# A change to a kernel

A Trainium2 kernel in raw Bass. Each change is traced through the code before it is run; then its result is given, and at the end why.

## The inputs

From the reference program:

~~~python
D_MODEL = 1024
BATCH = 1
SEQ = 256
DEPTH = 2
GRID_W = 64
D_GROUP = 256
N_GROUPS = 4
D_MIX = N_GROUPS * D_GROUP
HEAD_DIM = 64
CONV_A_WIDTH = 31
CONV_B_WIDTH = 3
SWA_Q_HEADS = D_GROUP // HEAD_DIM
SWA_KV_HEADS = 2
SWA_WINDOW = 128
SWA_BLOCK = 128
NA_HEADS = D_GROUP // HEAD_DIM
NA_KH_MAX = 8
NA_KW = 16
ROPE_THETA = 10000.0
EPS = 1e-6
NEG_INF = -1e30
SPLIT_SIZES = (
    D_GROUP, D_GROUP, D_GROUP,
    D_GROUP, D_GROUP, D_GROUP, D_GROUP,
    SWA_Q_HEADS * HEAD_DIM, SWA_KV_HEADS * HEAD_DIM,
    SWA_KV_HEADS * HEAD_DIM, D_GROUP,
    NA_HEADS * HEAD_DIM, NA_HEADS * HEAD_DIM,
    NA_HEADS * HEAD_DIM, D_GROUP,
)
D_IN = sum(SPLIT_SIZES)
D_MIX_2 = D_MODEL
FOX_WIDTH = D_MIX_2 // 4
DIL_WIDTH = D_MIX_2 // 4
HGRN_WIDTH = D_MIX_2 // 2
FOX_HEADS = FOX_WIDTH // HEAD_DIM
DIL_HEADS = DIL_WIDTH // HEAD_DIM
HGRN_EXPAND = 128
HGRN_HEADS = HGRN_WIDTH // HGRN_EXPAND
HGRN_VDIM = HGRN_WIDTH // HGRN_HEADS
HGRN_FDIM = HGRN_HEADS * HGRN_EXPAND
def setup_inputs(seed=0):
    out = dict(first_inputs(seed))
    for name, value in second_inputs(seed + 1).items():
        if name != "x":
            out[name + "_2"] = value
    return out
def setup_inputs(seed=0):
    import zlib
    import numpy as np
    out = dict(_drawn_inputs(seed))
    spreads = {}
    factors = {'conv_a_b': 4.641,
     'ln_a_g': 3.039,
     'ln_a_b': 8.0,
     'swa_sink': 8.0,
     'na_rpb': 5.955,
     'ffn1_norm_2': 4.644,
     'mix_norm_2': 4.104,
     'hgrn_lower_bounds_2': 31.968,
     'hgrn_out_norm_2': 22.678,
     'ffn2_norm_2': 5.581,
     'final_norm_2': 8.283}
    for name, (base, spread) in spreads.items():
        noise = np.random.default_rng([zlib.crc32(name.encode()), seed]).standard_normal(out[name].shape)
        drawn = base * np.exp(spread * noise) if base else spread * noise
        out[name] = jnp.asarray(drawn.astype(out[name].dtype))
    for name, factor in factors.items():
        out[name] = (out[name] * factor).astype(out[name].dtype)
    return out
~~~

## The kernel

This version passes the check below. Parts that the changes do not touch are left out, as marked.

~~~python
from contextlib import ExitStack
import numpy as np
import concourse.bass as bass
from concourse import mybir
F32 = mybir.dt.float32
F32R = mybir.dt.float32r
I32 = mybir.dt.int32
ACT = mybir.ActivationFunctionType
ALU = mybir.AluOpType
P = 128
TOKENS = 256
D = 1024
NCOL = 512
FF = 2816
NFF = FF // 256
NFT = FF // P
EPS = 1e-6
NEG = -1e30
TPU = 2
NR = 5
NS = 6
# ... lines 22 to 44 left out
def constants():
# ... lines 46 to 58 left out
    mult = ((d >= 0) & (d <= 128)).astype(np.int64) + ((d >= 0) & (d % 4 == 0)) + ((d >= 0) & (d % 16 == 0))
# ... lines 60 to 69 left out
    put("negh", np.full((P, 16), -0.5))
# ... lines 71 to 97 left out
UNIT = TPU * NCOL
START = tuple(sum(TILES[p] for p, _ in PHASES[:n]) for n in range(len(PHASES) + 1))
NTILES = START[-1]
NUNITS = NTILES // TPU
SPLIT_UNITS = 3
FUSED = PHASES.index(("f1", 0))
# ... lines 104 to 109 stand in the diff
MISC = {
    "b1": ("sum", "gate", "cq", "ck", "dq", "dk", "sC0a", "sC0b", "sD0a", "sD0b", "tC00", "tC01", "vC0", "sC1a", "sC1b",
           "tD00", "tD01", "vD0", "sD1a", "sD1b", "tC10", "tC11", "vC1", "tD10", "tD11", "vD1", "yC", "yD", "conv",
           "bx", "yA", "bz"),
    "f": ("sum", "rbc"),
    "mix": ("lb0", "lb1", "ff", "sum", "cum", "qk0", "qk1", "qk2", "qk3", "fq0", "fq1", "fk0", "fk1",
# ... lines 116 to 120 left out
def bank_plan():
    plan, count, pair, turn = {}, [0] * 8, 0, 0
    def use(n, name, bank):
        plan[n, name] = bank, count[bank]
        count[bank] += 1
    for n, (kind, _) in enumerate(PHASES):
        for c in range(7 if kind in ("b1", "mix") else NFF):
            for t in range(2):
                use(n, ("in", c, t), 2 * pair + t)
# ... lines 130 to 135 stand in the diff
        if n == FUSED:
            names = names + ("gfx",)
# ... lines 138 to 144 stand in the diff
def pieces(u):
    return TPU * min(u, SPLIT_UNITS) + max(u - SPLIT_UNITS, 0)
def piece_of(tile):
    u, j = divmod(tile, TPU)
    return pieces(u) + (j if u < SPLIT_UNITS else 0) + 1
def level_view(ap, n):
    return ap.rearrange("p (b s i) -> p b s i", s=2, i=n)
APART = ((64, slice(0, 64)), (32, slice(0, 32)), (32, slice(64, 96)))
def apart_slot(n, keys):
    return slice(0, 64) if n == 64 else slice(64 + keys.start // 2, 96 + keys.start // 2)
def program(nc, x_in, w_in, par_in, cst_in, lev_in, msk_in, pos_in, rpb_in, lng_in, lnb_in, out):
    ctx = ExitStack()
    def sb(name, shape, dt=F32, where=None):
        return (where or ctx).enter_context(nc.sbuf_tensor("s_" + name, shape, dt))
# ... lines 159 to 171 stand in the diff
    msk = sb("msk", [P, 5, 64], I32)
    cosd = sb("cosd", [P, 2, 8])
    sind = sb("sind", [P, 2, 8])
    lbc = sb("lbc", [P, 2, 2, 4])
    ffw = sb("ffw", [P, 2 * 64 + 120], F32R)
# ... lines 177 to 185 left out
    pb = [ctx.enter_context(nc.psum_tensor(f"pb{b}", [P, NCOL], F32)) for b in range(8)]
    junk = sb("junk", [P, 2, P], mybir.dt.bfloat16)
    sq = sb("sq", [P, 2, NCOL])
    ssum = sb("ssum", [P, TOKENS])
    rbc = sb("rbc", [P, 2, TOKENS])
    arena = ExitStack()
    hh = sb("hh", [P, NFT, TOKENS], F32R, arena)
    hl = sb("hl", [P, NFT, TOKENS], F32R, arena)
# ... lines 194 to 266 left out
    sums_at = (ssum[:, :], rbc[:, 1, :])
# ... lines 268 to 278 left out
    ld_gain, ld_par, ld_cst, ld_first = sem("ld_gain"), sem("ld_par"), sem("ld_cst"), sem("ld_first")
    ld_x = [sem(f"ld_x{q}") for q in range(4)]
    ld_w = [sem(f"ld_w{i}") for i in range(NR)]
    ld_ln, ld_nab, ld_lev, ld_late, st_out = sem("ld_ln"), sem("ld_nab"), sem("ld_lev"), sem("ld_late"), sem("st_out")
    main_done = sem("main_done")
    filled = {b: sem(f"filled{b}") for b in range(4, 8)}
    emptied = [sem(f"emptied{b}") for b in range(8)]
# ... lines 286 to 291 stand in the diff
    pads_done, nab_done, sig_done, conv_done = sem("pads_done"), sem("nab_done"), sem("sig_done"), sem("conv_done")
    bn_done, lnr_done, affine_done, act_a_done = sem("bn_done"), sem("lnr_done"), sem("affine_done"), sem("act_a_done")
    ya_done, cv_done, dv_done, rope_done = sem("ya_done"), sem("cv_done"), sem("dv_done"), sem("rope_done")
    yh_done, gate_c_done, gate_d_done = sem("yh_done"), sem("gate_c_done"), sem("gate_d_done")
    bcx_done, bconv_done, bsilu_done, yb_done = sem("bcx_done"), sem("bconv_done"), sem("bsilu_done"), sem("yb_done")
    sink_done, den_done = sem("sink_done"), sem("den_done")
    low_s = {a: sem("low_s" + a) for a in "CDFL"}
    exp_s = {a: sem("exp_s" + a) for a in "CDFL"}
    rec_s = {a: sem("rec_s" + a) for a in "CDFL"}
    lb_step, lb_exp, lb_done = sem("lb_step"), sem("lb_exp"), sem("lb_done")
    ffw_high, ffw_done, turn_step, turn_sin = sem("ffw_high"), sem("ffw_done"), sem("turn_step"), sem("turn_sin")
    am_zero, ones_done = sem("am_zero"), sem("ones_done")
# ... lines 304 to 310 stand in the diff
        return 2 * tile + t + 1
    def projected(n, c, t):
        return half(START[n] + 8 * c + 7, t)
    def out_done(n, q):
        return half(START[n] + (88 + 11 * q + 10 if PHASES[n][0] in ("f1", "f2") else 56 + 8 + 2 * q + 1), 1)
    def bank(n, name):
        return plan[n, name][0]
    def psum(n, name):
        return pb[plan[n, name][0]]
    def full(n, name):
        b, before = plan[n, name]
        return filled[b], before + 1
    def fill(n, name):
        return filled[plan[n, name][0]], 1
    def gone(n, name):
        b, before = plan[n, name]
        return emptied[b], before + 1
# ... lines 328 to 335 left out
    def sum_count(n, kind):
        return sq_item(n, 2 if n == END else 3, kind) + 1
    def rms_count(n):
        return n + 1 + (6 if n >= FUSED else 0)
# ... lines 340 to 348 left out
    def flat(ap):
        return ap.rearrange("p a b -> p (a b)")
# ... lines 351 to 353 left out
        return TOKENS if a in "CD" else P * (t + 1)
# ... lines 355 to 361 left out
    def pe_program(pe):
        at = [0]
        def claim(n, name):
            b, before = plan[n, name]
            if before:
                pe.wait_ge(emptied[b], before)
            return pb[b]
        def project_tokens(n, tile, c, k):
            u, j = divmod(tile, TPU)
            s = u % NS
            hi, lo = (w[:, s, NCOL * j:NCOL * (j + 1)] for w in (wh, wl))
            if j == 0 or u < SPLIT_UNITS:
                pe.wait_ge(low_done, piece_of(tile))
            if c == 0:
                pe.wait_ge(xl_done, x_parts(n) + k + 1)
            for t in range(2):
                ts = slice(P * t, P * (t + 1))
                o = (claim(n, ("in", c, t)) if k == 0 else psum(n, ("in", c, t)))[:, :]
                pe.matmul(o, xh[:, k, ts], hi, start=k == 0, stop=False)
                pe.matmul(o, xh[:, k, ts], lo, start=False, stop=False)
                pe.matmul(o, xl[:, k, ts], hi, start=False, stop=k == 7).then_inc(main_done, 1)
        def project_features(n, tile, c, k):
            u, j = divmod(tile, TPU)
            s = u % NS
            if j == 0 or u < SPLIT_UNITS:
                pe.wait_ge(low_done, piece_of(tile))
            if c == 0:
                pe.wait_ge(xl_done, x_parts(n) + k + 1)
            for i in range(2):
                o2 = claim(n, ("in", c, i)) if k == 0 else psum(n, ("in", c, i))
                for v in range(2):
                    w = slice(NCOL * j + P * (2 * i + v), NCOL * j + P * (2 * i + v + 1))
                    o = o2[:, TOKENS * v:TOKENS * (v + 1)]
                    pe.matmul(o, wh[:, s, w], xh[:, k, :], start=k == v == 0, stop=False, skip_group_check=True)
                    pe.matmul(o, wh[:, s, w], xl[:, k, :], start=False, stop=False, skip_group_check=True)
                    r = pe.matmul(o, wl[:, s, w], xh[:, k, :], start=False, stop=k == 7, skip_group_check=True)
                r.then_inc(main_done, 1)
        def project_out(n, tile, q, pair, first, last):
            u, j = divmod(tile, TPU)
            s = u % NS
            if j == 0:
                pe.wait_ge(low_done, piece_of(tile))
            o2 = claim(n, ("out", q)) if first else psum(n, ("out", q))
            for m, (ah, al) in enumerate(pair):
                for v in range(2):
                    w = slice(NCOL * j + TOKENS * m + P * v, NCOL * j + TOKENS * m + P * (v + 1))
                    o = o2[:, TOKENS * v:TOKENS * (v + 1)]
                    pe.matmul(o, wh[:, s, w], ah, start=first and m == v == 0, stop=False, skip_group_check=True)
# ... lines 410 to 415 stand in the diff
            ks = Y_ORDER[kind][4 * g + 2 * m:4 * g + 2 * m + 2]
            if q == 0:
                if kind == "b1" and ks[0] == 2:
                    pe.wait_ge(yb_done, l + 1)
                elif kind == "b1":
                    pe.wait_ge(*gone(n, {0: "yA", 4: "yC", 6: "yD"}[ks[0]]))
                else:
                    pe.wait_ge(*gone(n, {0: "yF", 2: "yL", 4: "g0", 6: "g1"}[ks[0]]))
            parts = y1 if kind == "b1" else (y2r if ks[0] > 3 else y2)
            project_out(n, tile, q, [tuple(p[:, k % (8 if kind == "b1" else 4), :] for p in parts) for k in ks],
                        g == m == 0, g == m == 1)
        def out_of_feed(n, tile, i):
# ... lines 428 to 434 stand in the diff
                tile = at[0]
                i = tile - START[n]
                if kind in ("b1", "mix"):
                    if i < 56:
                        project_tokens(n, tile, i // 8, i % 8)
# ... lines 440 to 446 left out
        def turn(o, src, last):
            r = pe.transpose(o, src, ident)
            if last is not None:
                r.then_inc(*last)
        def norm_sums(n, kinds):
            ones = cview("ones", 2)
            pe.wait_ge(sum_done, sum_count(n, kinds - 1))
            o = claim(n, "sum")
            if n == 0:
                pe.wait_ge(ld_cst, 16)
            for kind in range(kinds):
                for t in range(2):
                    c = 4 * kind + 2 * t
                    r = pe.matmul(o[:, c:c + 2], sums_at[kind][:, P * t:P * (t + 1)], ones, start=c == 0, stop=n != END,
                                  skip_group_check=True)
            if n != END:
                r.then_inc(*fill(n, "sum"))
        def spread(n, name, row, ready):
            pe.wait_ge(rms_step, ready)
            o = claim(n, name)
            for t in range(2):
                turn(o[:, P * t:P * (t + 1)], rs[:, row, t:t + 1].to_broadcast([P, P]), fill(n, name) if t else None)
        def score(n, a, t, q_of, k_of):
            nk = keys_of(a, t)
            for h in range(4):
                if h < 2:
                    claim(n, f"s{a}{t}" + "ab"[h])
# ... lines 474 to 476 left out
        def turn_weights(n, a, t):
# ... lines 478 to 480 left out
            for kt in range(keys_of(a, t) // P):
                name = f"t{a}{t}{kt}"
                o = claim(n, name)
                for h in range(4):
                    turn(o[:, P * h:P * (h + 1)], s[:, h, P * kt:P * (kt + 1)], fill(n, name) if h == 3 else None)
        def weigh(n, a, t, value):
# ... lines 487 to 489 left out
            o = claim(n, f"v{a}{t}")
# ... lines 491 to 495 left out
        def turn_block(n, name, src, count=2):
            o = claim(n, name)
# ... lines 498 to 579 left out
        def mixers2(n):
# ... lines 581 to 594 left out
            def levels(h, t):
                ex = exs[h % 2][:, t, :, :]
                lev0 = 1 - t
                pe.wait_ge(exk_done, exk_count(l, h, t))
# ... lines 599 to 741 left out
            for t in range(2):
                o = claim(n, f"o{t}")
# ... lines 744 to 756 left out
        for n, (kind, _) in enumerate(PHASES):
            if kind == "b1":
                mixers1(n)
            elif kind == "mix":
                mixers2(n)
# ... lines 762 to 774 stand in the diff
            return act.activation(o, src, ACT.Copy, scale=scale)
        def split(n, upto):
            while at[0] < min(START[n] // TPU + upto, NUNITS):
                u = at[0]
                r, s, parts = u % NR, u % NS, TPU if u < SPLIT_UNITS else 1
                w = UNIT // parts
                if u >= NS:
                    act.wait_ge(main_done, 2 * TPU * (u - NS + 1))
                for c in range(parts):
# ... lines 784 to 787 left out
                    copy(wh[:, s, w * c:w * (c + 1)], wraw[:, r, w * c:w * (c + 1)]).then_inc(high_done, 1)
                at[0] += 1
        def input_high(n, q):
            if n == 0:
                act.wait_ge(ld_x[q], 16)
# ... lines 793 to 796 left out
                act.wait_ge(gfg_done, 1)
            for k in (2 * q, 2 * q + 1):
                copy(xh[:, k, :], x[:, k, :], gain_of(n, k)).then_inc(xh_done, 1)
        def squares(n, q):
            for kind in range(kinds_of(n)):
                item = sq_item(n, q, kind)
# ... lines 803 to 808 stand in the diff
        def next_input(n, at_units):
            for q in range(4):
                split(n, at_units[q])
                if n + 1 < END:
# ... lines 813 to 822 stand in the diff
            st = at_of(a).stat
            for h in range(4):
                if h < 2:
                    act.wait_ge(low_s[a], low_count(l, t, h))
                else:
                    act.wait_ge(*gone(n, f"s{a}{t}" + "ab"[h % 2]))
                s = at_of(a).s[:, slot, h, 0:nk]
                act.activation(s, s, ACT.Exp, bias=st[:, slot, 0, h:h + 1], scale=-1.0,
# ... lines 831 to 834 left out
        def turned_weights(n, a, t, kt, before):
            name = f"t{a}{t}{kt}"
            act.wait_ge(*full(n, name))
            if before:
                act.wait_ge(*full(n, before))
            copy(at_of(a).pt[:, kt, :, :].rearrange("p h q -> p (h q)"), psum(n, name)[:, :]).then_inc(*empty(n, name))
        def y_high(n, name, parts, k):
            act.wait_ge(*full(n, name))
            copy(flat(parts[0][:, k:k + 2, :]), psum(n, name)[:, :]).then_inc(yh_done, 1)
        def mixers1(n):
            l = PHASES[n][1]
            r = lambda t: rs[:, NORM[n], t:t + 1]
            split(n, 9 if l else 11)
            act.wait_ge(rs_done, n + 1)
            for t in range(2):
                act.wait_ge(main_done, projected(n, 0, t))
                act.activation(ha[:, t, :], psum(n, ("in", 0, t))[:, 256:512], ACT.Sigmoid, scale=r(t)).then_inc(sig_done, 1)
            def padded():
                act.wait_ge(*full(n, "gate"))
                copy(hp[:, :, 15:271], psum(n, "gate")[:, :].rearrange("p (c t) -> p c t", c=2)).then_inc(*empty(n, "gate"))
            def window_values():
                for t in range(2):
                    act.wait_ge(main_done, projected(n, 1, t))
                    copy(cv[:, t, :], psum(n, ("in", 1, t))[:, 384:512], r(t)).then_inc(cv_done, 1)
# ... lines 859 to 868 left out
            act.wait_ge(*full(n, "cq"))
            copy(flat(cqt[:, :, :]), psum(n, "cq")[:, :]).then_inc(*empty(n, "cq"))
            split(n, 17)
            for t in range(2):
                act.wait_ge(main_done, projected(n, 2, t))
                o = psum(n, ("in", 2, t))
                copy(dqk[:, t, 0:256], o[:, 0:256], rs8[:, NORM[n], t:t + 1])
                copy(dqk[:, t, 256:512], o[:, 256:512], r(t)).then_inc(*empty(n, ("in", 2, t)))
            split(n, 18)
            act.wait_ge(*full(n, "dq"))
            copy(flat(dqt[:, :, :]), psum(n, "dq")[:, :]).then_inc(*empty(n, "dq"))
            act.wait_ge(*full(n, "dk"))
            copy(flat(dkt[:, :, :]), psum(n, "dk")[:, :]).then_inc(*empty(n, "dk"))
# ... lines 882 to 888 left out
            for t in range(2):
                act.wait_ge(main_done, projected(n, 3, t))
                copy(dv[:, t, :], psum(n, ("in", 3, t))[:, 0:256], r(t)).then_inc(dv_done, 1)
            for t in range(2):
                act.activation(az[:, t, :], psum(n, ("in", 3, t))[:, 256:512], ACT.Silu, scale=r(t)).then_inc(
# ... lines 894 to 909 left out
            for t in range(2):
                act.wait_ge(main_done, projected(n, 4, t))
                act.activation(cdz[:, t, :], psum(n, ("in", 4, t))[:, :], ACT.Silu, scale=r(t)).then_inc(
# ... lines 913 to 923 left out
            for t in range(2):
                act.wait_ge(main_done, projected(n, 5, t))
                copy(bcx[:, t, :], psum(n, ("in", 5, t))[:, 0:256], r(t)).then_inc(bcx_done, 1)
# ... lines 927 to 929 left out
            act.wait_ge(*full(n, "bx"))
            copy(bp[:, :, 1:257], psum(n, "bx")[:, :].rearrange("p (c t) -> p c t", c=2)).then_inc(*empty(n, "bx"))
# ... lines 932 to 935 left out
            for t in range(2):
                act.wait_ge(main_done, projected(n, 6, t))
                act.activation(bz[:, t, :], psum(n, ("in", 6, t))[:, 256:512], ACT.Silu, scale=r(t)).then_inc(bsilu_done, 1)
# ... lines 939 to 942 left out
            copy(flat(y1[0][:, 2:4, :]), flat(bacc[:, :, :])).then_inc(yh_done, 1)
            next_input(n, (38, 39, 40, 41))
        def feed(n):
# ... lines 946 to 950 left out
            def hidden_high(c):
                for j in range(2):
                    act.wait_ge(hb_done, NFT * fi + 2 * c + j + 1)
                    copy(hh[:, 2 * c + j, :], hb[:, j, :]).then_inc(hh_done, 1)
            split(n, 10 if n == FUSED else 8)
            for name, slot in (("rbc", RBC_SLOT[n]),) + ((("gfx", 1),) if n == FUSED else ()):
                act.wait_ge(*full(n, name))
                copy(rbc[:, slot, :], psum(n, name)[:, 0:TOKENS]).then_inc(*empty(n, name))
# ... lines 959 to 970 left out
        def mixers2(n):
# ... lines 972 to 975 left out
            for j in range(2):
                act.wait_ge(*full(n, f"lb{j}"))
                copy(lbb[:, j, :], psum(n, f"lb{j}")[:, :]).then_inc(*empty(n, f"lb{j}"))
            split(n, 6)
            act.wait_ge(*full(n, "ff"))
            copy(fzt[0:8, :], psum(n, "ff")[0:8, 0:TOKENS]).then_inc(fzt_done, 1)
# ... lines 982 to 985 left out
            act.activation(fz[:, 1, :, :], fz[:, 1, :, :], ACT.Exp, scale=-1.0).then_inc(fz_act, 1)
# ... lines 987 to 990 left out
            for t in range(2):
                act.wait_ge(main_done, projected(n, 0, t))
                o = psum(n, ("in", 0, t))[:, :]
                act.activation(fg[:, t, :], o, ACT.Sigmoid, scale=r(t)).then_inc(fsig_done, 1)
                act.activation(kk[:, t, :], o, ACT.Sigmoid, scale=rsn[:, NORM[n], t:t + 1]).then_inc(*empty(n, ("in", 0, t)))
# ... lines 996 to 1000 left out
            for t in range(2):
                split(n, 10 + t)
                act.wait_ge(lf_sum, 2 * l + t + 1)
                copy(lfh[:, t, :], fg[:, t, :]).then_inc(lfh_done, 1)
            split(n, 13)
            for t in range(2):
                act.wait_ge(main_done, projected(n, 1, t))
                act.activation(qq[:, t, :], psum(n, ("in", 1, t))[:, :], ACT.Silu, scale=r(t)).then_inc(*empty(n, ("in", 1, t)))
            def keys_queries(h):
                act.wait_ge(*full(n, f"qk{h}"))
                act.wait_ge(fg_step, 8 * l + 8)
                copy(qkt[:, h, :, :].rearrange("p a b -> p (a b)"), psum(n, f"qk{h}")[:, :]).then_inc(*empty(n, f"qk{h}"))
            def decays(h, t):
                for j in range(2):
                    name = f"e{h}{t}" + "ab"[j]
                    act.wait_ge(*full(n, name))
                    if h > 1:
                        act.wait_ge(*full(n, f"x{h - 2}"))
                    act.activation(exs[h % 2][:, t, 4 * j:4 * j + 4, :].rearrange("p a b -> p (a b)"), psum(n, name)[:, :],
                                   ACT.Exp).then_inc(*empty(n, name))
            def crossed(h):
                act.wait_ge(*full(n, f"x{h}"))
                copy(ax[:, h, :], psum(n, f"x{h}")[:, 0:P]).then_inc(*empty(n, f"x{h}"))
# ... lines 1024 to 1028 left out
            for t in range(2):
                act.wait_ge(main_done, projected(n, 2, t))
                o = [psum(n, ("in", 2, t))[:, 256 * j:256 * (j + 1)].rearrange("p (h d) -> p h d", h=4) for j in range(2)]
                copy(fqk[:, t, 0, :, 0:64], o[0], rs8[:, NORM[n], t:t + 1])
                copy(fqk[:, t, 1, :, 0:64], o[1], r(t)).then_inc(*empty(n, ("in", 2, t)))
            keys_queries(3)
            split(n, 18)
            for p in range(2):
                act.wait_ge(*full(n, f"fq{p}"))
                copy(flat(fqt[0:66, 2 * p:2 * p + 2, :]), psum(n, f"fq{p}")[0:66, :]).then_inc(*empty(n, f"fq{p}"))
# ... lines 1039 to 1045 left out
            for t in range(2):
                act.wait_ge(main_done, projected(n, 3, t))
                copy(vv[:, t, :], psum(n, ("in", 3, t))[:, :], r(t)).then_inc(*empty(n, ("in", 3, t)))
# ... lines 1049 to 1061 left out
            act.wait_ge(*full(n, "fk1"))
            for t in range(2):
                act.wait_ge(main_done, projected(n, 4, t))
                o = psum(n, ("in", 4, t))
                copy(dlqk[:, t, 0:256], o[:, 0:256], rs8[:, NORM[n], t:t + 1])
                copy(dlqk[:, t, 256:512], o[:, 256:512], r(t)).then_inc(*empty(n, ("in", 4, t)))
            crossed(2)
            split(n, 27)
            act.wait_ge(*full(n, "lq"))
            copy(flat(fqt[:, 0:2, :]), psum(n, "lq")[:, :]).then_inc(*empty(n, "lq"))
# ... lines 1072 to 1075 left out
            for t in range(2):
                act.wait_ge(main_done, projected(n, 5, t))
                act.activation(fg[:, t, :], psum(n, ("in", 5, t))[:, :], ACT.Sigmoid, scale=r(t)).then_inc(*empty(n, ("in", 5, t)))
# ... lines 1079 to 1085 left out
            for t in range(2):
                act.wait_ge(main_done, projected(n, 6, t))
                copy(hv[:, t, :], psum(n, ("in", 6, t))[:, :], r(t)).then_inc(*empty(n, ("in", 6, t)))
            y_high(n, "yL", y2, 2)
            split(n, 34)
            for i in range(8):
                t, h = divmod(i, 4)
# ... lines 1093 to 1096 left out
                               accum_out=hs[:, t, h:h + 1]).then_inc(hsq_done, 1)
            split(n, 36)
            for k in range(4):
                act.wait_ge(*full(n, f"g{k // 2}"))
                copy(y2r[0][:, k, :], psum(n, f"g{k // 2}")[:, TOKENS * (k % 2):TOKENS * (k % 2 + 1)],
# ... lines 1102 to 1107 stand in the diff
        for q in range(4):
            input_high(0, q)
            split(0, q + 1)
        split(0, 5)
        for q in range(4):
            squares(0, q)
        for n, (kind, _) in enumerate(PHASES):
# ... lines 1115 to 1120 left out
    def dve_program(dve):
        at = [0]
        def split(n, upto):
            while at[0] < min(START[n] // TPU + upto, NUNITS):
                u = at[0]
                r, s, parts = u % NR, u % NS, TPU if u < SPLIT_UNITS else 1
                w = UNIT // parts
                for c in range(parts):
                    dve.wait_ge(high_done, pieces(u) + c + 1)
                    part = slice(w * c, w * (c + 1))
                    dve.tensor_tensor(wl[:, s, part], wraw[:, r, part], wh[:, s, part].bitcast(F32),
                                      ALU.subtract).then_inc(low_done, 1)
                at[0] += 1
        def input_low(n, q):
            for k in (2 * q, 2 * q + 1):
                dve.wait_ge(xh_done, x_parts(n) + k + 1)
                dve.scalar_tensor_tensor(xl[:, k, :], x[:, k, :], gain_of(n, k), xh[:, k, :].bitcast(F32), ALU.mult,
                                         ALU.subtract).then_inc(xl_done, 1)
# ... lines 1139 to 1147 stand in the diff
                if n + 1 < END:
                    input_low(n + 1, q)
        def mean_squares(n):
            i = NORM[n]
            sums = lambda kind: psum(n, "sum")[:, 4 * kind:4 * kind + 4].rearrange("p (t s) -> p t s", s=2)[:, :, 0]
            dve.wait_ge(*full(n, "sum"))
            if n == FUSED:
                dve.tensor_scalar(ms[:, i, :], sums(0), 1.0 / D, EPS, ALU.mult, ALU.add)
                dve.tensor_scalar(ms[:, 10, :], sums(1), 1.0 / D, None, ALU.mult).then_inc(*empty(n, "sum"))
            else:
                dve.tensor_scalar(ms[:, i, :], sums(0), 1.0 / D, EPS, ALU.mult, ALU.add).then_inc(*empty(n, "sum"))
        def scores_low(n, a, t, mask, scale, before, sink=None):
            l = PHASES[n][1]
            nk, slot, st = keys_of(a, t), SLOT[a, t], at_of(a).stat
            if before:
                dve.wait_ge(*full(n, before))
            for h in range(4):
                name = f"s{a}{t}" + "ab"[h % 2]
                if h < 2:
                    dve.wait_ge(*full(n, name))
                dve.tensor_tensor_reduce(
                    at_of(a).s[:, slot, h, 0:nk], score_place(n, a, t, h), mask(h), -scale,
                    3.0e38 if sink is None else sink[:, h:h + 1], ALU.add, ALU.min, st[:, slot, 0, h:h + 1]).then_inc(
# ... lines 1171 to 1176 left out
        def reciprocals(n, a, t):
# ... lines 1178 to 1180 left out
            if a == "C":
                dve.tensor_tensor(st[:, slot, 1, :], st[:, slot, 1, :], st[:, slot, 2, :], ALU.add).then_inc(den_done, 1)
                dve.wait_ge(den_done, 2 * l + t + 1)
            dve.reciprocal(st[:, slot, 3, :], st[:, slot, 1, :]).then_inc(rec_s[a], 1)
        def weighed(n, a, t, o):
            l = PHASES[n][1]
            dve.wait_ge(*full(n, f"v{a}{t}"))
            dve.wait_ge(rec_s[a], 2 * l + t + 1)
            dve.tensor_tensor(
                o[:, t, :].rearrange("p (h d) -> p h d", h=4),
                psum(n, f"v{a}{t}")[:, 0:256].rearrange("p (h d) -> p h d", h=4),
                at_of(a).stat[:, SLOT[a, t], 3, :].unsqueeze(2).to_broadcast([P, 4, 64]), ALU.mult).then_inc(
                    *empty(n, f"v{a}{t}"))
        def y_low(n, name, parts, k):
            dve.wait_ge(yh_done, yh_count(n, name))
            dve.tensor_tensor(flat(parts[1][:, k:k + 2, :]), psum(n, name)[:, :], flat(parts[0][:, k:k + 2, :]).bitcast(F32),
                              ALU.subtract).then_inc(*empty(n, name))
        def lower_bounds_start():
# ... lines 1199 to 1206 left out
            dve.tensor_tensor(s, e0, e1, ALU.add).then_inc(lb_step, 1)
            dve.wait_ge(lb_step, 4)
            dve.reciprocal(s, s).then_inc(lb_step, 1)
        def lower_bounds_end():
# ... lines 1211 to 1217 left out
            dve.tensor_tensor(c[1], e0, e1, ALU.add).then_inc(lb_step, 1)
# ... lines 1219 to 1221 left out
            for j in range(2):
# ... lines 1223 to 1225 left out
                dve.tensor_scalar(lbc[:, j, 0, :], c[j], -1.0, 1.0, ALU.mult, ALU.add).then_inc(lb_done, 1)
# ... lines 1227 to 1233 left out
        def mixers1(n):
# ... lines 1235 to 1237 left out
            def conv(upto):
                while taps[0] < upto:
                    j = taps[0]
                    for ct in range(2):
                        w = pcol("aw", 62 * l + 31 * ct + j)
                        if j == 0:
# ... lines 1244 to 1247 left out
                            dve.tensor_scalar(acc[:, ct, :], hp[:, ct, 0:256], w, pcol("ab", 2 * l + ct), ALU.mult,
                                              ALU.add).then_inc(conv_done, 1)
                        else:
                            dve.wait_ge(conv_done, 62 * l + 2 * (j - 1) + ct + 1)
                            dve.scalar_tensor_tensor(acc[:, ct, :], hp[:, ct, j:j + 256], w, acc[:, ct, :], ALU.mult,
                                                     ALU.add).then_inc(conv_done, 1)
                    taps[0] += 1
            def rotate(t):
# ... lines 1256 to 1270 left out
                dve.tensor_tensor(cr1[:, t, :], cr1[:, t, :], cr2[:, t, :], ALU.add).then_inc(rope_done, 1)
# ... lines 1272 to 1289 left out
            def short_conv(first, last):
                for j in range(first, last):
                    for ct in range(2):
# ... lines 1293 to 1296 left out
                        else:
                            dve.wait_ge(bconv_done, 6 * l + 2 * (j - 1) + ct + 1)
                            dve.scalar_tensor_tensor(bacc[:, ct, :], bp[:, ct, j:j + 256], w, bacc[:, ct, :], ALU.mult,
                                                     ALU.add).then_inc(bconv_done, 1)
            def layer_norm():
                o = psum(n, "conv")
                dve.wait_ge(*full(n, "conv"))
# ... lines 1304 to 1342 left out
            dve.wait_ge(*full(n, "ck"))
# ... lines 1344 to 1437 left out
        def feed(n):
# ... lines 1439 to 1447 left out
            def hidden(c):
                for j in range(2):
                    dve.wait_ge(sg_done, NFT * fi + 2 * c + j + 1)
                    dve.tensor_tensor(hb[:, j, :], sg[:, j, :], gu[:, j, 1, :], ALU.mult).then_inc(hb_done, 1)
            def hidden_low(c):
                for j in range(2):
                    dve.wait_ge(hh_done, NFT * fi + 2 * c + j + 1)
# ... lines 1455 to 1481 left out
        def mixers2(n):
# ... lines 1483 to 1490 left out
            for t in range(2):
                dve.scalar_tensor_tensor(fz[:, 0, t, :], o[:, 8 * t:8 * t + 4], r(t), pcols("foxb", 4 * l, 4), ALU.mult,
                                         ALU.add).then_inc(fz_step, 1)
                dve.wait_ge(fz_step, 5 * l + 2 * t + 1)
                dve.scalar_tensor_tensor(fz[:, 0, t, :], o[:, 8 * t + 4:8 * t + 8], r(t), fz[:, 0, t, :], ALU.mult,
                                         ALU.add).then_inc(*(empty(n, "ff") if t else (fz_step, 1)))
# ... lines 1497 to 1502 left out
            def forget_gate(t):
# ... lines 1504 to 1510 left out
                dve.tensor_tensor(f, f, lbb[:, 1, :], ALU.add).then_inc(fg_step, 1)
# ... lines 1512 to 1519 left out
            dve.wait_ge(*full(n, "cum"))
# ... lines 1521 to 1524 left out
            for t in range(2):
                dve.wait_ge(lfln_done, 4 * l + 3 + t)
                dve.tensor_tensor(fg[:, t, :], fg[:, t, :], ho[:, t, :], ALU.add).then_inc(lf_sum, 1)
# ... lines 1528 to 1539 left out
            for p in range(2):
                dve.wait_ge(*full(n, f"fk{p}"))
                dve.tensor_copy(flat(fkt[0:66, 2 * p:2 * p + 2, :]), psum(n, f"fk{p}")[0:66, :]).then_inc(*empty(n, f"fk{p}"))
            def weights_head(h, t):
# ... lines 1544 to 1546 left out
                if t == 0:
                    dve.tensor_tensor(ex[:, 0, :], ex[:, 0, :], qkt[:, h, 0, 0:P], ALU.mult).then_inc(exk_done, 1)
            def weights(h, t, first, last):
                ex = exs[h % 2][:, t, :, :]
                lev0 = 1 - t
                for v in range(first, last):
# ... lines 1553 to 1558 left out
                    dve.tensor_tensor(eb, eb, qk, ALU.mult).then_inc(exk_done, 1)
            def weights_tail(h):
                ex = exs[h % 2][:, 1, :, :]
                dve.tensor_tensor(ex[:, 7, :], ex[:, 7, :], qkt[:, h, 1, P:TOKENS], ALU.mult).then_inc(exk_done, 1)
# ... lines 1563 to 1571 left out
            def blocks(h, t):
                name, step = f"l{h}{t}", 7 * (8 * l + 2 * h + t)
                o = psum(n, name)
                dve.wait_ge(*full(n, name))
# ... lines 1576 to 1578 left out
                for m, keys in APART:
                    dve.tensor_copy(am[keys, h, t, keys.start + m:keys.stop + m], o[keys, apart_slot(m, keys)]).then_inc(am_done, 1)
                for v in range(2, 7):
                    m = 64 >> v
                    b = lambda ap: ap.rearrange("p (b i) -> p b i", i=m)
                    dve.wait_ge(am_done, step + v + 1)
                    dve.copy_predicated(level_view(am[:, h, t, :], m)[:, :, 1, :], b(msk[:, v - 2, :]),
                                        b(o[:, 64 * v:64 * (v + 1)])).then_inc(*((am_done, 1) if v < 6 else empty(n, name)))
            def turned_weights(a, t, before):
                name = f"t{a}{t}0"
                dve.wait_ge(*full(n, name))
                if before:
                    dve.wait_ge(*full(n, before))
# ... lines 1592 to 1596 left out
            def turn_dilated(t):
# ... lines 1598 to 1609 left out
                dve.tensor_tensor(x2, tmp[2], tmp[3], ALU.add).then_inc(turned_done, 1)
            def head_values(t):
                dve.wait_ge(*full(n, f"o{t}"))
# ... lines 1613 to 1656 left out
            dve.wait_ge(*full(n, "lk"))
            dve.tensor_copy(flat(fkt[:, 0:2, :]), psum(n, "lk")[:, :]).then_inc(*empty(n, "lk"))
# ... lines 1659 to 1664 left out
            dve.wait_ge(*full(n, "yF"))
# ... lines 1666 to 1696 left out
        for n, (kind, _) in enumerate(PHASES):
            if kind == "b1":
                mixers1(n)
            elif kind == "mix":
                mixers2(n)
            else:
# ... lines 1703 to 1713 stand in the diff
                for kind in range(kinds_of(n)):
                    item = sq_item(n, q, kind)
                    first, second = (sq[:, item % 2, TOKENS * v:TOKENS * (v + 1)] for v in range(2))
                    pool.wait_ge(sq_done, 2 * item + 2)
                    if q == 0:
                        if n:
                            pool.wait_ge(*full(n - 1, "sum"))
                        pool.tensor_tensor(sums_at[kind], first, second, ALU.add).then_inc(sum_done, 1)
                    else:
                        pool.tensor_tensor(first, first, second, ALU.add).then_inc(pair_done, 1)
                        pool.wait_ge(pair_done, item - sq_item(n, 0, kinds_of(n) - 1) + pairs_before(n))
                        pool.wait_ge(sum_done, item + 1 - kinds_of(n))
                        pool.tensor_tensor(sums_at[kind], sums_at[kind], first, ALU.add).then_inc(sum_done, 1)
        def pairs_before(n):
            return 3 * n + (3 if n > FUSED else 0)
        def root(n):
            i = NORM[n]
            half_power = cview("negh", 2)
            pool.wait_ge(*gone(n, "sum"))
# ... lines 1733 to 1736 left out
            if n == FUSED:
# ... lines 1738 to 1744 left out
                pool.tensor_scalar(m2, m2, EPS, None, ALU.add).then_inc(rms_step, 1)
# ... lines 1746 to 1750 left out
            if n != END:
                pool.tensor_scalar(rs8[:, i, :], rs[:, i, :], 0.125, None, ALU.mult)
                pool.tensor_scalar(rsn[:, i, :], rs[:, i, :], -1.0, None, ALU.mult).then_inc(rs_done, 1)
        def mixers1(n):
# ... lines 1755 to 1764 left out
            for j, src in enumerate((lng_in, lnb_in)):
                pool.dma_start(ln[:, j, :], bcast(src, 256, 256 * l)).then_inc(ld_ln, 16)
            pool.wait_ge(ld_nab, 16 * (l + 1))
            for t in range(2):
                pool.tensor_tensor(nab[:, t, :, :], nab[:, t, :, :], cview("nat", 64).unsqueeze(1).to_broadcast([P, 16, 64]),
                                   ALU.add).then_inc(nab_done, 1)
# ... lines 1771 to 1773 left out
            pool.tensor_scalar(lnr[:, :], bmv[:, :, 1], EPS, None, ALU.add).then_inc(lnr_done, 1)
# ... lines 1775 to 1778 left out
            pool.tensor_tensor(an[:, :, :], an[:, :, :], ln[:, 0:1, :].to_broadcast([P, 2, 256]), ALU.mult).then_inc(affine_done, 1)
            pool.wait_ge(affine_done, 2 * l + 1)
            pool.tensor_tensor(an[:, :, :], an[:, :, :], ln[:, 1:2, :].to_broadcast([P, 2, 256]), ALU.add).then_inc(affine_done, 1)
        def rotation():
# ... lines 1783 to 1792 left out
            pool.tensor_tensor(a, cview("freq", 8).unsqueeze(1).to_broadcast([P, 2, 8]),
                               posf[:, :].unsqueeze(2).to_broadcast([P, 2, 8]), ALU.mult).then_inc(turn_step, 1)
            for d, (magic, hi, lo) in enumerate(digits):
                after()
                pool.tensor_scalar(h, a, magic, magic, ALU.add, ALU.subtract).then_inc(turn_step, 1)
# ... lines 1798 to 1802 left out
                pool.tensor_scalar(m, f, whole, whole, ALU.add, ALU.subtract).then_inc(turn_step, 1)
# ... lines 1804 to 1808 left out
                pool.tensor_tensor(f, f, t1, ALU.add).then_inc(turn_step, 1)
# ... lines 1810 to 1812 left out
                else:
                    pool.tensor_tensor(total, total, f, ALU.add).then_inc(turn_step, 1)
# ... lines 1815 to 1817 left out
            pool.tensor_tensor(total, total, t1, ALU.add).then_inc(turn_step, 1)
            for dst, quarter in ((sind, 0.0), (cosd, 0.25)):
                after()
                pool.tensor_scalar(t1, total, quarter, None, ALU.add).then_inc(turn_step, 1)
                after()
                pool.tensor_scalar(m, t1, whole, whole, ALU.add, ALU.subtract).then_inc(turn_step, 1)
# ... lines 1824 to 1829 left out
        def mixers2(n):
# ... lines 1831 to 1840 left out
            hs8 = flat(hs[:, :, :])
            pool.wait_ge(hsq_done, 8 * (l + 1))
            pool.tensor_scalar(hs8, hs8, 1.0 / P, EPS, ALU.mult, ALU.add).then_inc(hrms_step, 1)
# ... lines 1844 to 1848 left out
        for n, (kind, _) in enumerate(PHASES):
            if kind == "b1":
                mixers1(n)
            elif kind == "mix":
                mixers2(n)
            else:
                root(n)
                if n == FUSED:
# ... lines 1857 to 1862 stand in the diff
        def load_unit(u):
            if u >= NR:
                sp.wait_ge(low_done, pieces(u - NR + 1))
            sp.dma_start(wraw[:, u % NR, :], w_in[u]).then_inc(ld_w[u % NR], 16)
        def load_bias(n):
# ... lines 1868 to 1874 stand in the diff
        load_x(1)
        for u in range(1, NR):
            load_unit(u)
            if u < 3:
                load_x(u + 1)
        sp.dma_start(cst[:, :], cst_in[:, :]).then_inc(ld_cst, 16)
        for u in range(NR, NUNITS):
            load_unit(u)
            if u == 14:
                load_bias(0)
            elif u == 28:
                sp.dma_start(flat(msk[:, :, :]), msk_in[:, :]).then_inc(ld_late, 16)
# ... lines 1887 to 1894 stand in the diff
    with nc.Block() as block:
        @block.sync
        def _(e):
            sp_program(e)
        @block.scalar
# ... lines 1900 to 1912 left out
def block1_columns():
    at = {g: 256 * i for i, g in enumerate(B1_GROUPS)}
# ... lines 1915 to 1925 left out
def pack_weights(a, phases):
    out = np.empty((sum(TILES[p] for p, _ in phases), P, NCOL), np.float32)
    n = 0
    def chunks(w):
# ... lines 1930 to 1932 left out
        m //= NCOL
        out[n:n + k * m].reshape(m, k, P, NCOL)[...] = w.reshape(k, P, m, NCOL).transpose(2, 0, 1, 3)
# ... lines 1935 to 1945 left out
    for p, l in phases:
# ... lines 1947 to 1952 left out
        else:
            name = "ffn1" if p == "f1" else "ffn2"
            g, u = a[name + "_w_gate_2"][l], a[name + "_w_up_2"][l]
            chunks(np.stack([g.reshape(D, NFT, P), u.reshape(D, NFT, P)], 2).reshape(D, 2 * FF))
# ... lines 1957 to 2012 left out
~~~

## The check

Each version is built for the chip and then run in the instruction-level simulator with its race detector on. The run must end, and the outputs must be finite and agree with the reference within bounds. A version can fail by a data race, a semaphore race, a deadlock, NaN or inf, wrong values, a read of memory that it has not written, or a refusal by the build. The simulator fills memory that was never written with NaN and refuses most reads of bytes that still belong to an earlier tile. The race detector takes semaphore waits and drains, with what follows from them, as order. Queue order serves between TensorE's matmuls and transposes, except in the row-tile case below; on another engine it does not order a compute instruction's write after an earlier compute instruction's read, whatever the distance. It also counts as data races, when nothing orders them, two engines on one PSUM bank and 32-partition quadrant, reads included; two matmuls from different row tiles of one tiling mode into one bank and quadrant; and two Pool instructions in which different Q7 cores both read or both write the same 16 partitions, the cores being counted from each operand's start partition. A wait on an engine's compute instruction covers its earlier compute instructions. Most reads of SBUF or PSUM bytes last written under another tensor's name are refused, padding included.

## Change 1, to the kernel above

~~~diff
--- before.py
+++ after.py
@@ -104,6 +104,7 @@
 END = len(PHASES)
 RBC_SLOT = {2: 0, 4: 1, 5: 0, 7: 1}
 TURN_STEPS = 62
+LAST_OUT = (("out", 3), ("out", "3b"))
 FEEDS = [n for n, (kind, _) in enumerate(PHASES) if kind in ("f1", "f2")]
 NORM = {n: n for n in range(END)}
 NORM[END] = 11
@@ -130,6 +131,8 @@
             pair = 1 - pair
         for q in range(4):
             use(n, ("out", q), 2 * pair + q % 2)
+            if n == END - 1 and q == 3:
+                use(n, LAST_OUT[1], 2 * (1 - pair))
             if q % 2:
                 pair = 1 - pair
         names = MISC[kind if kind in MISC else "f"]
@@ -138,7 +141,7 @@
         for name in names:
             use(n, name, 4 + turn % 4)
             turn += 1
-    for name in ("sum", "last"):
+    for name in ("sum", "last", "last2"):
         use(END, name, 4 + turn % 4)
         turn += 1
     return plan
@@ -159,13 +162,13 @@
     def sem(name):
         return ctx.enter_context(nc.semaphore(name))
     wraw = sb("wraw", [P, NR, UNIT])
-    sb("gap0", [P, 16])
     wh = sb("wh", [P, NS, UNIT], F32R)
     wl = sb("wl", [P, NS, UNIT], F32R)
-    sb("gap1", [P, 16])
     x = sb("x", [P, 8, TOKENS])
+    sb("gap0", [P, 16])
     xh = sb("xh", [P, 8, TOKENS], F32R)
     xl = sb("xl", [P, 8, TOKENS], F32R)
+    sb("gap1", [P, 16])
     cst = sb("cst", [P, NCST])
     par = sb("par", [P, NPAR])
     mlev = sb("mlev", [P, NLEV], F32R)
@@ -286,6 +289,7 @@
     high_done, low_done = sem("high_done"), sem("low_done")
     xh_done, xl_done, xs_done = sem("xh_done"), sem("xl_done"), sem("xs_done")
     sq_done, pair_done, sum_done, last_sq = sem("sq_done"), sem("pair_done"), sem("sum_done"), sem("last_sq")
+    last_x, last_kept = sem("last_x"), sem("last_kept")
     ms_done, rms_step, rs_done, gfg_done = sem("ms_done"), sem("rms_step"), sem("rs_done"), sem("gfg_done")
     junk_done, gained = sem("junk_done"), sem("gained")
     sg_done, hb_done, hh_done, hl_done = sem("sg_done"), sem("hb_done"), sem("hh_done"), sem("hl_done")
@@ -304,7 +308,8 @@
     fzt_done, fz_step, fz_act, cum_done = sem("fzt_done"), sem("fz_step"), sem("fz_act"), sem("cum_done")
     fsig_done, kk_done, fg_step, lfln_done = sem("fsig_done"), sem("kk_done"), sem("fg_step"), sem("lfln_done")
     lf_sum, lfh_done, lf_done, dia_done = sem("lf_sum"), sem("lfh_done"), sem("lf_done"), sem("dia_done")
-    exk_done, am_done, last_done = sem("exk_done"), sem("am_done"), sem("last_done")
+    exk_done, am_done = sem("exk_done"), sem("am_done")
+    last_done = [sem(f"last_done{q}") for q in range(4)]
     rot_done, turned_done = sem("rot_done"), sem("turned_done")
     hsq_done, hrms_step, hgate_done, y2h_done = sem("hsq_done"), sem("hrms_step"), sem("hgate_done"), sem("y2h_done")
     def half(tile, t):
@@ -410,6 +415,19 @@
                     pe.matmul(o, wh[:, s, w], al, start=False, stop=False, skip_group_check=True)
                     r = pe.matmul(o, wl[:, s, w], ah, start=False, stop=last and m == 1, skip_group_check=True)
             r.then_inc(main_done, 2)
+        def project_last(n, tile, pair, first, last):
+            u, j = divmod(tile, TPU)
+            s = u % NS
+            if j == 0:
+                pe.wait_ge(low_done, piece_of(tile))
+            for v, name in enumerate(LAST_OUT):
+                o = (claim(n, name) if first else psum(n, name))[:, 0:TOKENS]
+                for m, (ah, al) in enumerate(pair):
+                    w = slice(NCOL * j + TOKENS * m + P * v, NCOL * j + TOKENS * m + P * (v + 1))
+                    pe.matmul(o, wh[:, s, w], ah, start=first and m == 0, stop=False, skip_group_check=True)
+                    pe.matmul(o, wh[:, s, w], al, start=False, stop=False, skip_group_check=True)
+                    r = pe.matmul(o, wl[:, s, w], ah, start=False, stop=last and m == 1, skip_group_check=True)
+                r.then_inc(main_done, 1)
         def out_of_mixers(n, tile, i):
             g, q, m = i // 8, i % 8 // 2, i % 2
             kind, l = PHASES[n]
@@ -428,7 +446,8 @@
             q, f = i // 11, 2 * (i % 11)
             if q == 0:
                 pe.wait_ge(hl_done, NFT * FEEDS.index(n) + f + 2)
-            project_out(n, tile, q, [(hh[:, j, :], hl[:, j, :]) for j in (f, f + 1)], f == 0, f == NFT - 2)
+            project = project_last if n == END - 1 and q == 3 else lambda n, tile, *a: project_out(n, tile, q, *a)
+            project(n, tile, [(hh[:, j, :], hl[:, j, :]) for j in (f, f + 1)], f == 0, f == NFT - 2)
         def tiles(n, upto):
             kind = PHASES[n][0]
             while at[0] < START[n] + upto:
@@ -762,13 +781,15 @@
             else:
                 feed(n)
         ones = cview("ones", 2)
-        pe.wait_ge(last_sq, 2)
         o = psum(END, "sum")
         for c in range(2 * TOKENS // P):
+            if c % 2 == 0:
+                pe.wait_ge(last_sq, c // 2 + 1)
             r = pe.matmul(o[:, 2 * (c % 2):2 * (c % 2) + 2], sq[:, 1, P * c:P * (c + 1)], ones, start=False, stop=c > 1,
                           skip_group_check=True)
         r.then_inc(*fill(END, "sum"))
         spread(END, "last", NORM[END], rms_count(END))
+        spread(END, "last2", NORM[END], rms_count(END))
     def act_program(act):
         at = [0]
         def copy(o, src, scale=1.0):
@@ -803,6 +824,8 @@
                 if item > 1:
                     act.wait_ge(sum_done, item - 1)
                 for v in range(2):
+                    if n == END and q == 3:
+                        act.wait_ge(last_x, v + 1)
                     act.activation(sq[:, item % 2, TOKENS * v:TOKENS * (v + 1)], x[:, 2 * q + v, :], ACT.Square,
                                    scale=pcol("gf", 2 * q + v) if kind else 1.0).then_inc(
                                        last_sq if n == END and q == 3 else sq_done, 1)
@@ -813,10 +836,14 @@
                     input_high(n + 1, q)
                     squares(n + 1, q)
                 else:
-                    act.wait_ge(*gone(n, ("out", q)))
+                    if q < 3:
+                        act.wait_ge(*gone(n, ("out", q)))
                     squares(END, q)
                     copy(y[:, 2 * q, :], x[:, 2 * q, :], pcol("gl", 2 * q))
                     copy(y[:, 2 * q + 1, :], x[:, 2 * q + 1, :], pcol("gl", 2 * q + 1)).then_inc(gained, 1)
+            if n + 1 == END:
+                act.wait_ge(*full(END, "last2"))
+                copy(ssum[:, :], psum(END, "last2")[:, 0:TOKENS]).then_inc(last_kept, 1)
         def exponential(n, a, t):
             l = PHASES[n][1]
             nk, slot = keys_of(a, t), SLOT[a, t]
@@ -1102,6 +1129,7 @@
                      pcol("hn", 4 * l + k)).then_inc(y2h_done, 1)
             next_input(n, (38, 39, 40, 41))
         act.dma_start(par[:, 0:NGAIN], par_in[:, 0:NGAIN]).then_inc(ld_gain, 16)
+        act.dma_start(flat(x[:, 0:2, :]), x_in[:, 0:NCOL]).then_inc(ld_x[0], 16)
         act.dma_start(par[:, NGAIN:], par_in[:, NGAIN:]).then_inc(ld_par, 16)
         act.wait_ge(junk_done, 1)
         copy(junk[:, 0, 0:1], junk[:, 0, 0:1])
@@ -1139,9 +1167,16 @@
         def next_input(n, scale, at_units):
             for q in range(4):
                 split(n, at_units[q])
-                dve.wait_ge(main_done, out_done(n, q))
+                if n + 1 < END or q < 3:
+                    dve.wait_ge(main_done, out_done(n, q))
                 if n == FUSED and q == 0:
                     dve.wait_ge(xs_done, 8)
+                if n + 1 == END and q == 3:
+                    for v, name in enumerate(LAST_OUT):
+                        dve.wait_ge(main_done, out_done(n, q) - 1 + v)
+                        xs = x[:, 6 + v, :]
+                        dve.scalar_tensor_tensor(xs, psum(n, name)[:, 0:TOKENS], scale, xs, ALU.mult, ALU.add).then_inc(last_x, 1)
+                    return
                 xs = flat(x[:, 2 * q:2 * q + 2, :])
                 dve.scalar_tensor_tensor(xs, psum(n, ("out", q))[:, :], scale, xs, ALU.mult, ALU.add).then_inc(
                     *empty(n, ("out", q)))
@@ -1703,11 +1738,11 @@
                 feed(n)
         mean_squares(END)
         dve.wait_ge(*full(END, "last"))
-        for q in range(4):
+        for q in (0, 2, 3):
             yq = y[:, 2 * q:2 * q + 2, :]
             dve.wait_ge(gained, q + 1)
             dve.tensor_tensor(yq, yq, psum(END, "last")[:, 0:TOKENS].unsqueeze(1).to_broadcast([P, 2, TOKENS]),
-                              ALU.mult).then_inc(last_done, 1)
+                              ALU.mult).then_inc(last_done[q], 1)
     def pool_program(pool):
         def add_squares(n):
             for q in range(3 if n == END else 4):
@@ -1857,6 +1892,10 @@
                     rotation()
             add_squares(n + 1)
         root(END)
+        yq = y[:, 2:4, :]
+        pool.wait_ge(gained, 2)
+        pool.wait_ge(last_kept, 1)
+        pool.tensor_tensor(yq, yq, ssum[:, :].unsqueeze(1).to_broadcast([P, 2, TOKENS]), ALU.mult).then_inc(last_done[1], 1)
     def sp_program(sp):
         def load_x(q):
             sp.dma_start(flat(x[:, 2 * q:2 * q + 2, :]), x_in[:, NCOL * q:NCOL * (q + 1)]).then_inc(ld_x[q], 16)
@@ -1868,7 +1907,6 @@
             if n:
                 sp.wait_ge(*gone(n - 1, ("out", 3)))
             sp.dma_start(nab[:, :, :, :].rearrange("p a b c -> p (a b c)"), rpb_in[PHASES[n][1]]).then_inc(ld_nab, 16)
-        load_x(0)
         for j, landed in enumerate((ld_w[0], ld_first)):
             c = slice(NCOL * j, NCOL * (j + 1))
             sp.dma_start(wraw[:, 0, c], w_in[0, :, c]).then_inc(landed, 16)
@@ -1887,8 +1925,8 @@
                 sp.dma_start(posi[:, :], pos_in[:, :]).then_inc(ld_late, 16)
             elif u == 49:
                 load_bias(1)
-        for q in range(4):
-            sp.wait_ge(last_done, q + 1)
+        for q in (0, 2, 1, 3):
+            sp.wait_ge(last_done[q], 1)
             sp.dma_start(out[:, NCOL * q:NCOL * (q + 1)], flat(y[:, 2 * q:2 * q + 2, :])).then_inc(st_out, 16)
         sp.wait_ge(st_out, 64)
         sp.wait_ge(ld_par, 16)
~~~

### Trace

1. Hunks in order.
- `LAST_OUT` names two PSUM uses, `("out", 3)` and `("out", "3b")`.
- `bank_plan`: for n = END-1 = 7, "3b" takes bank `2 * (1 - pair)`; END gains "last2" on the next bank of the 4..7 rotation.
- SBUF: `gap0` and `gap1` move; no size changes.
- Semaphores: `last_x` and `last_kept` are new; `last_done` becomes four.
- `project_last`: two banks, columns 0:256, `main_done` +1 per v; `out_of_feed` picks it for n = 7, q = 3.
- PE tail: the `last_sq` wait is split by c; a second `spread` into "last2".
- ACT: `squares` waits `last_x`; the `gone(n, ("out", 3))` wait is dropped; "last2" is copied to `ssum`; the load of `x[:, 0:2]` moves to the ACT queue.
- DVE: split residual update for q = 3; final scaling for q in (0, 2, 3).
- Pool: scales `y[:, 2:4]` by `ssum`.
- SP: `load_x(0)` removed; stores in order 0, 2, 1, 3.

2. Does "3b" find a free bank? RBC_SLOT keys 2, 4, 5, 7 put END at 8. With pair p at the start of the out loop: out0 on 2p, out1 on 2p+1, flip, out2 on 2(1-p), out3 on 2(1-p)+1. At q = 3 `pair` is 1-p, so "3b" gets 2(1-(1-p)) = 2p, the bank of out0. Its `before` is out0's count plus 1, so `claim` waits `emptied[2p]` up to the value that DVE's `.then_inc(*empty(n, ("out", q)))` at q = 0 sets. That DVE instruction waits only `out_done(n, 0)` and its splits, none of which need tiles of q = 3. Nothing later in the plan uses banks 0..3, so the missing `empty` on out3 and "3b" starves no claim.

3. Accumulation in `project_last`. Each v owns a bank, and `start=first and m == 0` is set on the first matmul into each. The Trainium skill, "PSUM — Partial Sum Buffer", states that a start clears the written-bits of its own 2 KiB bank only, so v = 1 leaves the partial sum of v = 0 intact. The slice `w` equals that of `project_out`, so v = 0 is feature chunk 6 and v = 1 chunk 7, matching `x[:, 6 + v, :]`. The lambda passes `(pair, first, last)` after `q`, the order of the signature.

4. `main_done` counts. Each tile still adds 2, now as 1 + 1. The last tile is T = START[7] + 88 + 33 + 10 = START[7] + 131, and `out_done(7, 3)` = 2T + 2. DVE v = 0 waits 2T + 1, raised by the last matmul into out3; v = 1 waits 2T + 2, raised by the last into "3b". While DVE reads bank 2(1-p)+1, PE writes bank 2p: different banks. Only PE raises `main_done`, and the even thresholds in ACT's `split` keep their meaning.

5. `last_x` and `last_sq`. DVE writes `x[:, 6]` (last_x = 1), then `x[:, 7]` (2). ACT waits v + 1 before each Square, and its later `copy(y, x[:, 6..7])` follows both waits. Do ACT's earlier reads of `x[:, 6:8]`, from `input_high(7, 3)` and `squares(7, 3)`, precede the DVE write? `squares` feeds `sum_done`, then phase 7's `norm_sums` on PE, which precedes 2T + 1; that covers the earlier `input_high`. On PE, c = 0, 1 read `sq[:, 1, 0:256]` after last_sq ≥ 1 and c = 2, 3 read 256:512 after ≥ 2, the halves written at v = 0 and v = 1. Besides the whole-bank update and its `empty`, which the split update replaces, the `return` skips only `input_low`, already excluded for n + 1 = END.

6. ACT overwrites `ssum`. Who touched it last? Pool writes it in `add_squares(END)` and PE reads it in `norm_sums(END)` after `sum_done`. The call of `norm_sums(END, …)` is left out; it must come before the `start=False` matmuls on `psum(END, "sum")`, since it holds the claim and the start. ACT waits `full(END, "last2")`, raised by a later transpose, which covers that PE read and, through `sum_done`, Pool's writes. Pool's read waits `last_kept`. No unordered access to `ssum` remains.

7. Bank of "last2". With "sum" on 4 + t%4, "last" is on t+1 and "last2" on t+2: three distinct banks, so ACT reading "last2" and DVE reading "last" do not collide. The MISC list for phase 7 is ("sum", "rbc") at t-2 and t-1, so "last2" reuses phase 7's "sum" bank, emptied by `mean_squares(7)`; the claim passes. `filled` of that bank rises by one, only from PE, to `before + 1`. Pool's `full(n - 1, "sum")` wait on it is passed long before. `rs` is read after the same `rms_step` wait.

8. Pool's new instruction. Operands `y` and `ssum` are SBUF, partitions 0..127, with a broadcast middle dim of the kind `pool.tensor_tensor(an, an, ln[...].to_broadcast(...))` uses; no PSUM. All operands start at partition 0, so each Q7 core keeps its own 16 partitions. `gained ≥ 2` covers both ACT copies of q = 1. DVE touches chunks 0:2, 4:6, 6:8 only. Is there a cycle? ACT's copy needs PE spread, which needs `rms_step` from `root(END)`, issued on Pool before the new waits; `mean_squares(END)` needs `last_sq`, raised before ACT's wait. The chain is linear. The declaration of `y` is left out; its writer stays ACT under the same name.

9. Stores. Each `last_done[q]` has one increment of 1 and one wait; `st_out` reaches 64 from four DMAs. Six semaphores are added and one removed, net 5.

10. The moved load. ACT is a hardware DMA queue according to the Trainium skill, "DMA: Bandwidth & Descriptors". The copy is the same as `load_x(0)`, plain float32, alone on `ld_x[0]`, and `act.wait_ge(ld_x[q], 16)` stands before the first read. The removed call carried no wait. DVE reads `x` after `xh_done`.

11. The gaps are never read; the total is unchanged. Tensors from `cst` on keep their addresses, while `wh`, `wl` and `x` shift by multiples of 64 bytes, and `xh`, `xl` by 64 bytes, which keeps element alignment. The allocations behind `arena` are left out.

12. No step found an unordered access, a count out of step or an illegal operand. The riskiest new access is ACT's write to `ssum`, closed by `act.wait_ge(*full(END, "last2"))`, with Pool's read closed by `pool.wait_ge(last_kept, 1)`; next is PE's reuse of out0's bank, closed by `claim`. The version is expected to pass.

Verdict before the run: it passes the check (chance of passing: 85 in 100).

### Result

The version passed the check. It also gave the right result on a Trainium2 chip.

## Why change 1 passed

A near version failed with a data race:

~~~text
PsumBankConflict: PSUM bank conflict (core 0): DVE READ(pb4) and the earlier Activation READ(pb4) both use PSUM bank 4, partitions 0-31, and nothing orders them: the earlier instruction is Activation instruction #1044 and engine DVE is only synchronized with Activation instructions through #1041.
Prior Instruction I-3347 : ACT Activation wait:S[filled4]>=53 out=[dt.float32@s_ssum_set:[[256, 128], [1, 256]]] in=[dt.float32@pb4_set:[[512, 128], [1, 256]], 0, 1, 0] func=ActivationFunctionType.Copy  update:S[last_kept]++1
[cut]
~~~

From that version to this one:

~~~diff
--- before.py
+++ after.py
@@ -142,5 +142,5 @@
             use(n, name, 4 + turn % 4)
             turn += 1
-    for name in ("sum", "last"):
+    for name in ("sum", "last", "last2"):
         use(END, name, 4 + turn % 4)
         turn += 1
@@ -790,4 +790,5 @@
         r.then_inc(*fill(END, "sum"))
         spread(END, "last", NORM[END], rms_count(END))
+        spread(END, "last2", NORM[END], rms_count(END))
     def act_program(act):
         at = [0]
@@ -842,6 +843,6 @@
                     copy(y[:, 2 * q + 1, :], x[:, 2 * q + 1, :], pcol("gl", 2 * q + 1)).then_inc(gained, 1)
             if n + 1 == END:
-                act.wait_ge(*full(END, "last"))
-                copy(ssum[:, :], psum(END, "last")[:, 0:TOKENS]).then_inc(last_kept, 1)
+                act.wait_ge(*full(END, "last2"))
+                copy(ssum[:, :], psum(END, "last2")[:, 0:TOKENS]).then_inc(last_kept, 1)
         def exponential(n, a, t):
             l = PHASES[n][1]
~~~

The tail of this change has ACT and DVE reading the spread row of `rs` out of PSUM at the same time. ACT's `copy(ssum[:, :], ...)` waits only on the bank's `filled` semaphore. DVE's `tensor_tensor(yq, yq, psum(END, "last")...)` waits on `full(END, "last")` and `gained`, and every `gained` increment sits on an ACT copy issued before the `ssum` copy. No wait orders the two reads. The rule that decides is the check's: two engines on one bank and quadrant race, reads included. The Trainium skill, "PSUM — Partial Sum Buffer", states the same for trn2, with ScalarE-read against VectorE-read measured to collide.

The passing version keeps the readers apart by bank. `for name in ("sum", "last", "last2")` puts "last2" on the next bank of the rotation, `spread(END, "last2", ...)` fills it, and ACT reads `psum(END, "last2")`.

The near version had ACT copy from `psum(END, "last")`. Its message names that copy: I-3347, `pb4` into `s_ssum`, updating `last_kept`, Activation #1044, with DVE synchronized only through #1041, which by counting back is likely the second `Square` of q = 3, the one that raises `last_sq` to 2 (the two `y` copies of q = 3 stand between it and the `ssum` copy). The DVE read of `pb4` is likely the final scaling. In the kernel before the change, the printed lines give "last" one reader, DVE. The near version on a chip: not run.

The trace in hindsight. Step 7 decided it: "sum", "last" and "last2" take three consecutive banks of the 4..7 rotation, so ACT and DVE read different banks. Step 12 ranked the `ssum` write and the reuse of out0's bank as riskiest and left out the bank separation that the near run shows to matter. Step 6 rested on the left-out call of `norm_sums(END, …)`; step 7 on the left-out `feed` lines for the call of `mean_squares(7)` that empties the bank "last2" reuses; steps 8 and 11 on the unprinted `y` and `arena` allocations. The pass settles these for the checker, and the chip run gave the right result.

To carry over. When a change adds a second engine reading a PSUM result, check that either a semaphore orders the two reads or each engine has its own bank (or quadrant); a shared wait on the producer does not order the readers against each other.
